# A change to a kernel

A Trainium2 kernel in raw Bass. Each change is traced through the code before it is run; then its result is given, and at the end why.

## The inputs

From the reference program:

~~~python
D_MODEL = 1024
BATCH = 1
SEQ = 512
DEPTH = 2
MEM_LEN = 256
D_FF = 2816
CONV_CH = 256
CONV_W = 31
SC_CH = 256
SC_W = 3
N_HEADS = 8
HEAD_DIM = 64
ATT_W = N_HEADS * HEAD_DIM
IDX_HEADS = 4
IDX_DIM = 64
TOPK_MAX = 256
Q_BLOCK = 128
ROPE_THETA = 10000.0
XA_HEADS = 4
XA_DIM = D_MODEL // XA_HEADS
MIX_W = CONV_CH + SC_CH + ATT_W
SPLIT_SIZES = (CONV_CH, CONV_CH,
               SC_CH, SC_CH, SC_CH,
               ATT_W, ATT_W, ATT_W,
               IDX_HEADS * IDX_DIM, IDX_DIM, IDX_HEADS)
N_IN = sum(SPLIT_SIZES)
SPLIT_POINTS = tuple(int(v) for v in np.cumsum(SPLIT_SIZES)[:-1])
IDX_SCALE = (IDX_HEADS ** -0.5) * (IDX_DIM ** -0.5)
EPS = 1e-6
MLA_HEADS = 4
MLA_NOPE = 128
MLA_ROPE = 64
MLA_V = 128
MLA_Q_RANK = 384
MLA_KV_RANK = 256
MLA_ROPE_BASE = 10000.0
GLA_HEADS = 4
GLA_DK = 32
GLA_DV = 64
GLA_GATE_RANK = 16
GLA_GATE_NORM = 16.0
GLA_CHUNK = 64
RET_HEADS = 4
RET_DK = 32
RET_DV = 64
RET_CHUNK = 64
RET_ROPE_BASE = 10000.0
D_IN = sum(IN_SIZES)
def setup_inputs(seed=0):
    out = dict(first_inputs(seed))
    for name, value in second_inputs(seed + 1).items():
        if name != "x":
            out[name + "_2"] = value
    return out
def setup_inputs(seed=0):
    import zlib
    import numpy as np
    out = dict(_drawn_inputs(seed))
    spreads = {}
    factors = {'ffn1_norm': 3.982,
     'conf_ln_g': 4.667,
     'conf_ln_b': 3.669,
     'xa_norm': 8.0,
     'mem_norm': 8.0,
     'ffn2_norm': 3.561,
     'final_norm': 3.674,
     'mla_q_norm_2': 6.896,
     'mla_out_norm_2': 9.217,
     'gla_b_gate_2': 8.0,
     'gla_out_norm_2': 21.883,
     'ret_out_norm_2': 33.301,
     'ffn_norm_2': 3.228,
     'ffn_conv_b_2': 4.66,
     'final_norm_2': 21.581}
    for name, (base, spread) in spreads.items():
        noise = np.random.default_rng([zlib.crc32(name.encode()), seed]).standard_normal(out[name].shape)
        drawn = base * np.exp(spread * noise) if base else spread * noise
        out[name] = __import__('jax').numpy.asarray(drawn.astype(out[name].dtype))
    for name, factor in factors.items():
        out[name] = (out[name] * factor).astype(out[name].dtype)
    return out
~~~

## The kernel

This version passes the check below. Parts that the changes do not touch are left out, as marked.

~~~python
import numpy as np
import concourse.bass as bass
from concourse import mybir
F32 = mybir.dt.float32
F32R = mybir.dt.float32r
I32 = mybir.dt.int32
U8 = mybir.dt.uint8
ACT = mybir.ActivationFunctionType
ALU = mybir.AluOpType
AXX = mybir.AxisListType.X
P = 128
S = 512
T = S // P
D = 1024
KD = D // P
L = 2
F = 2816
KF = F // P
M = 256
MT = M // P
# ... lines 21 to 26 left out
CONVW = 31
# ... lines 28 to 43 left out
LEAD = 2
FIRST_BLOCK = (0, 4, 7, 9)
# ... lines 46 to 51 left out
class Signal:
    def __init__(self, sem, per_layer, lead):
        self.sem, self.per_layer, self.lead = sem, per_layer, lead
    def __call__(self, layer, n):
        return layer * self.per_layer + (n + self.lead)
class Chunk:
    def __init__(self, stack_start, per_layer, layer, c, i=0):
        self.n = layer * per_layer + i * 2 + (stack_start + c)
        self.half = layer * (per_layer // 2) + i + (stack_start + c) // 2
        self.slot = c % 2
def program(nc, x_in, mem_in, pos_in, par1, par2, convpar, consts, masks, gate_w,
# ... lines 63 to 81 left out
    hh = place("h_hi", [KD, S], F32R)
    yf_at = top[0]
    hl = place("h_lo", [KD, S], F32R)
# ... lines 85 to 95 left out
    p2 = place("params2", [NPAR2])
# ... lines 97 to 225 left out
    bank = [banks[:, i, :] for i in range(8)]
    class Ring:
        raw_in = [nc.alloc_semaphore("ring_raw_in0"), nc.alloc_semaphore("ring_raw_in1")]
        hi = nc.alloc_semaphore("ring_hi")
        split = nc.alloc_semaphore("ring_split")
        done = nc.alloc_semaphore("ring_done")
    leads += [(Ring.split, LEAD), (Ring.done, LEAD)]
# ... lines 233 to 239 left out
    par1_in, par2_in = sig("par1_in", 16), sig("par2_in", 16)
    cpar_in = sig("cpar_in", 16)
    tables2_in = sig("tables2_in", 16 * 8)
    class NormSems:
        sq = sig("norm_squared", 0)
        sum = sig("norm_summed", 0, LEAD)
        spread = sig("norm_spread", 0)
        inv = sig("norm_inverse", 0)
        rstd = sig("norm_rstd", 0)
        dg = sig("norm_diag", 0)
        scaled = sig("norm_scaled", 0)
# ... lines 251 to 257 stand in the diff
            self.spread = Signal(NormSems.spread.sem, 2 * per_norms, 2 * norms)
# ... lines 259 to 275 stand in the diff
        gated = sig("ffn_gated", 0)
        conv = sig("ffn_conv", 0)
        silu = sig("ffn_silu", 0, LEAD)
        act = sig("ffn_act", 0, LEAD)
        act_hi = sig("ffn_act_hi", 0, LEAD)
        act_lo = sig("ffn_act_lo", 0)
    class Ffn:
        def __init__(self, name, norm, before, per):
            self.norm = norm
            self.rstd = Signal(FfnSems.rstd.sem, per, before)
            self.gate = Signal(FfnSems.gate.sem, per * KF, before * KF + LEAD)
            self.gated = Signal(FfnSems.gated.sem, per * KF, before * KF)
            self.conv = Signal(FfnSems.conv.sem, 3 * KF, 0)
            self.silu = Signal(FfnSems.silu.sem, per * KF, before * KF + LEAD)
            self.act = Signal(FfnSems.act.sem, per * KF, before * KF + LEAD)
            self.act_hi = Signal(FfnSems.act_hi.sem, per * KF, before * KF + LEAD)
            self.act_lo = Signal(FfnSems.act_lo.sem, per * KF, before * KF)
            self.x = sig(name + "_x", KD, KD)
# ... lines 294 to 306 left out
    class Attention:
        def __init__(self, heads, outs, before, per):
            self.items, self.outs = heads * T, outs
            def item(s, lead=0):
                return Signal(s.sem, per[0] * T, before[0] * T + lead)
            self.score, self.neg = item(AttentionSems.score), item(AttentionSems.neg)
            self.max, self.exp = item(AttentionSems.max, 4), item(AttentionSems.exp, 4)
            self.inv, self.prob = item(AttentionSems.inv), item(AttentionSems.prob)
            self.turn, self.pt_hi = item(AttentionSems.turn, 4), item(AttentionSems.pt_hi)
            self.pt_lo = item(AttentionSems.pt_lo, LEAD)
            self.out = Signal(AttentionSems.out.sem, per[0], before[0] + LEAD)
            self.y_hi = Signal(AttentionSems.y_hi.sem, per[1], before[1] + 2 * LEAD)
            self.y_lo = Signal(AttentionSems.y_lo.sem, per[1], before[1] + 2 * LEAD)
    ffn1, ffn2, ffn3 = Ffn("ffn1", ffn1norm, 0, 2), Ffn("ffn2", ffn2norm, 1, 2), Ffn("ffn3", ffn3norm, 2 * L, 1)
# ... lines 321 to 343 left out
    wo_x = sig("wo_x", KD, LEAD)
# ... lines 345 to 365 left out
    out2_x = sig("out2_x", KD, LEAD)
    def par1_at(group, k):
        return p1[:, group * KD + k:group * KD + k + 1]
# ... lines 369 to 371 left out
    QN0, KN0, MO0, GB0, GO0, RO0, FN0 = KD, KD + 3, KD + 5, KD + 9, KD + 10, KD + 12, KD + 14
    FIN2 = FN0 + KD
    def f32(ap):
        return ap.bitcast(F32)
# ... lines 376 to 379 left out
    def gate(v, cell):
        v.memset(gate_cells[:, cell:cell + 1], 0.0)
    def load(sp, ch, src, width):
        sp.wait_ge(Ring.split, ch.n + 1)
        sp.dma_start(raw[:, ch.slot, 0:width], src).then_inc(Ring.raw_in[ch.slot], 16)
    def split(g, ch, src, width):
        g.wait_ge(Ring.raw_in[ch.slot], ch.half * 16 + 16)
        g.wait_ge(Ring.done, ch.n + 1)
        g.tensor_tensor(wh[:, ch.slot, 0:width], raw[:, ch.slot, 0:width], one[:, 0:1].to_broadcast([P, width]),
                        ALU.mult).then_inc(Ring.hi, 1)
        g.wait_ge(Ring.hi, ch.n + 1)
        g.tensor_tensor(wl[:, ch.slot, 0:width], raw[:, ch.slot, 0:width], f32(wh[:, ch.slot, 0:width]),
                        ALU.subtract).then_inc(Ring.split, 1)
    def takes_over(eng, ch):
        eng.wait_ge(Ring.split, ch.n + LEAD)
    def split_hi(act, ch):
        act.wait_ge(Ring.raw_in[ch.slot], ch.half * 16 + 16)
        act.wait_ge(Ring.done, ch.n + 1)
        act.activation(wh[:, ch.slot, 0:A], raw[:, ch.slot, 0:A], ACT.Copy).then_inc(Ring.hi, 1)
    def split_lo(v, ch):
        v.wait_ge(Ring.hi, ch.n + 1)
        v.tensor_tensor(wl[:, ch.slot, 0:A], raw[:, ch.slot, 0:A], f32(wh[:, ch.slot, 0:A]), ALU.subtract)\
            .then_inc(Ring.split, 1)
    def stack1_chunks(eng, l, visit, after_inputs=None, shared=True):
        def at(c, i=0):
            return Chunk(0, C1, l, c, i)
# ... lines 406 to 417 left out
        def pairs(first, end):
            with eng.Fori(0, (end - first) // 2) as i:
                for s in range(2):
                    visit(eng, at(61 + first + s, i), mid[l * MIX1_CHUNKS + i * 2 + (first + s), :, :], A)
        pairs(5, 25)
        if after_inputs is not None:
# ... lines 424 to 433 left out
    def stack2_chunks(eng, l, visit):
        def at(c, i=0):
            return Chunk(L * C1, C2, l, c, i)
# ... lines 437 to 442 left out
        with eng.Fori(0, KD) as i:
            for s in range(2):
                visit(eng, at(MIX2_CHUNKS + 2 * KF + s, i), dn3[l * 16 + i * 2 + s, :, :], DN)
    def swap_halves(act, dst, src, half, sem):
# ... lines 447 to 454 stand in the diff
    def norm_act_root(act, n, l):
        act.wait_ge(n.inv.sem, n.inv(l, 2))
        act.activation(st[:, 2, 0:n.tiles], st[:, 1, 0:n.tiles], ACT.Sqrt).then_inc(n.rstd.sem, 1)
    def norm_act_hi(act, n, l, hi_dst, width=S, between=None):
        for k in range(n.k):
            if between is not None:
                between(k)
            act.wait_ge(n.scaled.sem, n.scaled(l, k + 1))
            act.activation(hi_dst(k), hf[:, k % 2, 0:width], ACT.Copy).then_inc(n.hi.sem, 1)
    def norm_dve_sum_tile(v, n, l, k, width=S):
        v.wait_ge(n.sq.sem, n.sq(l, k + 1))
        if k == 0:
            v.tensor_scalar(ssum[:, 0:width], sq[:, 0, 0:width], 1.0, None, ALU.mult).then_inc(n.sum.sem, 1)
        else:
            v.wait_ge(n.sum.sem, n.sum(l, k))
            v.tensor_tensor(ssum[:, 0:width], ssum[:, 0:width], sq[:, k % 2, 0:width], ALU.add)\
                .then_inc(n.sum.sem, 1)
# ... lines 472 to 483 stand in the diff
            .then_inc(n.inv.sem, 1)
        v.wait_ge(n.inv.sem, n.inv(l, 1))
        v.reciprocal(st[:, 1, 0:n.tiles], st[:, 0, 0:n.tiles]).then_inc(n.inv.sem, 1)
    def refine_root(v, root, square, tmp, sem, done):
        v.tensor_tensor(tmp, root, root, ALU.mult).then_inc(sem, 1)
        v.wait_ge(sem, done + 1)
        v.scalar_tensor_tensor(tmp, tmp, -0.5, square, ALU.mult, ALU.mult).then_inc(sem, 1)
        v.wait_ge(sem, done + 2)
        v.scalar_tensor_tensor(root, tmp, 1.5, root, ALU.add, ALU.mult).then_inc(sem, 1)
        v.wait_ge(sem, done + 3)
    def norm_dve_diagonals(v, n, l):
        v.wait_ge(n.rstd.sem, n.rstd(l, 1))
        refine_root(v, st[:, 2, 0:n.tiles], st[:, 0, 0:n.tiles], st[:, 1, 0:n.tiles], n.inv.sem, n.inv(l, 2))
# ... lines 497 to 505 stand in the diff
        for k in range(n.k):
# ... lines 507 to 515 stand in the diff
                    .then_inc(n.scaled.sem, 1)
            if plain_dst is None and k >= 1:
                lo(k - 1)
            if between is not None:
                between(k)
        if plain_dst is None:
            lo(n.k - 1)
    def norm_pe_totals(pe, n, l):
        pe.wait_ge(n.sum.sem, n.sum(l, n.k))
        for t in range(n.tiles):
            mm = pe.matmul(bank[6][:, t:t + 1], ssum[:, t * P:(t + 1) * P], ones[:, 0:1], start=True, stop=True)
        mm.then_inc(n.spread.sem, 1)
    def norm_pe_spread(pe, n, l):
        pe.wait_ge(n.dg.sem, n.dg(l, 1))
        for t in range(n.tiles):
            mm = pe.matmul(bank[7][:, t * P:(t + 1) * P], ones[:, :], dg[:, 0, t, :], start=True, stop=True)
        mm.then_inc(n.spread.sem, 1)
    def norm_act(act, n, l, src, ready, hi_dst=None, width=S):
        norm_act_squares(act, n, l, src, ready, width)
        norm_act_root(act, n, l)
        if hi_dst is not None:
            norm_act_hi(act, n, l, hi_dst, width)
    def norm_dve(v, n, l, src, gain, hi_dst=None, lo_dst=None, plain_dst=None, width=S):
        norm_dve_inverse(v, n, l)
        norm_dve_diagonals(v, n, l)
        norm_dve_scale(v, n, l, src, gain, hi_dst, lo_dst, plain_dst, width)
# ... lines 542 to 544 left out
    def x_tile(k):
        return x[:, k, :]
    def hh_tile(k):
        return hh[:, k, :]
    def hl_tile(k):
        return hl[:, k, :]
    def column_tile(pe, ch, out, k_tiles, m_hi, m_lo, first=0, ready=None):
        for k in range(k_tiles):
            if ready is not None:
                ready(k)
            b = (first + k) * P
            mm = mm3(pe, out, wh[:, ch.slot, b:b + P], wl[:, ch.slot, b:b + P], m_hi(k), m_lo(k),
                     k == 0, k == k_tiles - 1)
        return mm
    def landed(pe, ch):
        pe.wait_ge(Ring.split, ch.n + 1 + LEAD)
# ... lines 561 to 581 stand in the diff
                for half in range(2):
                    ch = at(2 * KF + half, i * 2 + s)
                    landed(pe, ch)
                    pe.wait_ge(f.act_lo.sem, f.act_lo(l, KH * (half + 1)))
                    for k in range(KH):
                        mm = mm3(pe, bank[4 + s][:, :], wh[:, ch.slot, k * P:(k + 1) * P],
# ... lines 588 to 596 stand in the diff
                tile = i * 2 + s
                act.wait_ge(f.gate.sem, f.gate(l, tile + 1))
                if conv:
                    act.wait_ge(f.act.sem, f.act(l, i * 2 + (s - 1)))
                    act.activation(cv[:, s, 0:S], gs[:, s, :], ACT.Identity, bias=cpar[:, bass.ds(tile, 1), 3],
                                   scale=cpar[:, bass.ds(tile, 1), 2]).then_inc(f.conv.sem, 1)
                    act.wait_ge(f.conv.sem, f.conv(l, tile * 3 + 3))
                    act.activation(sg[:, s, :], cv[:, s, 0:S], ACT.Silu).then_inc(f.silu.sem, 1)
                else:
                    act.wait_ge(f.act.sem, f.act(l, i * 2 + (s - 1)))
# ... lines 607 to 614 stand in the diff
        v.tensor_scalar(rstd_rows[:, :], bank[7][:, :], 1.0, None, ALU.mult).then_inc(f.rstd.sem, 1)
        v.wait_ge(f.rstd.sem, f.rstd(l, 1))
        gate(v, 7)
        with v.Fori(0, KF // 2) as i:
            for s in range(2):
                tile = i * 2 + s
                products_done(v, at(0, tile))
                v.tensor_tensor(gs[:, s, :], bank[s][:, :], rstd_rows[:, :], ALU.mult).then_inc(f.gate.sem, 1)
                if conv:
                    for lag in (1, 2):
                        v.wait_ge(f.conv.sem, f.conv(l, tile * 3 + lag))
                        v.scalar_tensor_tensor(cv[:, s, lag:S], gs[:, s, 0:S - lag],
                                               cpar[:, bass.ds(tile, 1), 2 - lag], cv[:, s, lag:S],
                                               ALU.mult, ALU.add).then_inc(f.conv.sem, 1)
                v.wait_ge(f.silu.sem, f.silu(l, tile + 1))
                v.tensor_tensor(sg[:, s, :], sg[:, s, :], rstd_rows[:, :], ALU.mult).then_inc(f.gated.sem, 1)
                products_done(v, at(1, tile))
                v.wait_ge(f.gated.sem, f.gated(l, tile + 1))
                v.wait_ge(f.act_hi.sem, f.act_hi(l, i * 2 + (s - 1)))
                v.tensor_tensor(af[:, s, :], sg[:, s, :], bank[2 + s][:, :], ALU.mult).then_inc(f.act.sem, 1)
                v.wait_ge(f.act_hi.sem, f.act_hi(l, tile + 1))
                v.tensor_tensor(al[:, bass.ds(tile, 1), :], af[:, s, :], f32(ah[:, bass.ds(tile, 1), :]),
                                ALU.subtract).then_inc(f.act_lo.sem, 1)
        def add(d):
# ... lines 639 to 645 stand in the diff
            if s < a.items:
                pe.wait_ge(freed.sem, freed(l, s - NB + 1))
                emit_score(s // T, s % T, bank[score_banks[s % NB]]).then_inc(a.score.sem, 1)
            if AHEAD <= s < a.items + AHEAD:
# ... lines 650 to 661 left out
    def attention_act(act, a, l, scale, unmasked_banks, key_tiles, t_hi, emit_y):
        for s in range(a.items + AHEAD + LAG + 2):
            if s < a.items:
# ... lines 665 to 667 left out
                src = probs[:, s % 4, 0:n]
                if unmasked_banks is not None:
                    src = bank[unmasked_banks[s % len(unmasked_banks)]][:, 0:n]
                act.activation(probs[:, s % 4, 0:n], src, ACT.Exp, bias=small[:, s % 4, 1:2], scale=scale,
                               accum_out=small[:, s % 4, 2:3]).then_inc(a.exp.sem, 1)
            if AHEAD <= s < a.items + AHEAD:
# ... lines 674 to 678 left out
                act.activation(t_hi[h % 2][:, 0:n, t * P:(t + 1) * P],
                               bank[2 + i % 2][:, 0:n * P].rearrange("p (n q) -> p n q", n=n), ACT.Copy)\
# ... lines 681 to 685 left out
    def attention_dve(v, a, l, scale, score_banks, bias_of, key_tiles, t_hi, t_lo, emit_y):
        for s in range(a.items + AHEAD + LAG + 3):
            if s < a.items:
# ... lines 689 to 695 left out
                else:
                    v.tensor_tensor_reduce(probs[:, s % 4, 0:n], scores, bias_of(s % T), 1.0, TAKEN,
                                           ALU.add, ALU.max, small[:, s % 4, 0:1]).then_inc(a.max.sem, 1)
# ... lines 699 to 709 left out
            if AHEAD + 1 <= s <= a.items + AHEAD:
# ... lines 711 to 714 left out
                v.tensor_tensor(t_lo[h % 2][:, 0:n, t * P:(t + 1) * P],
                                bank[2 + i % 2][:, 0:n * P].rearrange("p (n q) -> p n q", n=n),
                                f32(t_hi[h % 2][:, 0:n, t * P:(t + 1) * P]), ALU.subtract).then_inc(a.pt_lo.sem, 1)
# ... lines 718 to 736 left out
    def kv_parts(i):
        if i < 8:
            return km_hi[:, i, :], km_lo[:, i, :], M
        half, mt = (i - 8) // 2, (i - 8) % 2
# ... lines 741 to 745 left out
    def mix1_pe(pe, l):
        norm_pe(pe, mixnorm, l)
        def tile(j, ready=None):
# ... lines 749 to 751 left out
            column_tile(pe, ch, bank[j % 2][:, :], KD, hh_tile, hl_tile, ready=ready).then_inc(Ring.done, 1)
        tile(0, lambda k: pe.wait_ge(mixnorm.lo.sem, mixnorm.lo(l, k + 1)))
        for j in range(1, 4):
            tile(j)
        ch = at1(l)(64)
# ... lines 757 to 760 left out
        mm.then_inc(Ring.done, 1)
# ... lines 762 to 788 left out
        for c in range(4):
# ... lines 790 to 802 left out
            mm.then_inc(Ring.done, 1)
# ... lines 804 to 827 left out
    def short_conv(g, l):
# ... lines 829 to 838 left out
        for lag in range(1, 3):
            first = 4 * lag - 2
# ... lines 841 to 850 left out
    def xat_pe(pe, l):
# ... lines 852 to 864 left out
        for half in range(2):
# ... lines 866 to 877 left out
        for d in range(KD):
# ... lines 879 to 881 left out
            column_tile(pe, ch, bank[d % 2][:, :], KD, hh_tile, hl_tile,
                        ready=lambda k: pe.wait_ge(xanorm.lo.sem, xanorm.lo(l, k + 1))).then_inc(Ring.done, 1)
# ... lines 884 to 905 left out
    def mix1_act(act, l):
# ... lines 907 to 948 left out
        for k in range(2):
            act.wait_ge(ln_y.sem, ln_y(l, k + 1))
            act.activation(acc[:, k, :], acc[:, k, :], ACT.Silu, bias=p1[:, LB0 + k:LB0 + k + 1],
                           scale=p1[:, LG0 + k:LG0 + k + 1]).then_inc(ya.sem, 1)
# ... lines 953 to 966 left out
    def xat_act(act, l):
# ... lines 968 to 970 left out
        def ready(a, k):
            if k == KD - 1:
                takes_over(a, mem_w_chunk(l, 1))
                split_hi(a, mem_w_chunk(l, 1))
            a.wait_ge(out1_x.sem, out1_x(l, k + 1))
        norm_act_squares(act, xanorm, l, x_tile, ready)
        def kv(i):
            if i < 8:
                split_hi(act, mem_w_chunk(l, i + 2))
            hi, _, n = kv_parts(i)
            products_done(act, kv_chunk(l, i))
            act.activation(hi, kv_bank(i)[:, 0:n], ACT.Copy).then_inc(kv_hi.sem, 1)
# ... lines 983 to 987 left out
        norm_act_hi(act, xanorm, l, hh_tile,
                    between=lambda k: split_hi(act, mem_w_chunk(l, 10 + k)) if k < KD - 1 else None)
        for i in range(8, 12):
            kv(i)
        for d in range(KD):
            products_done(act, mid_chunk(l, XQ_CHUNK + d))
            act.activation(qx_hi[:, d, :], bank[d % 2][:, :], ACT.Copy).then_inc(qx_hi_s.sem, 1)
# ... lines 995 to 999 left out
    def rotate(v, raw_tile, swapped, cos, sin, tmp, hi, lo, sem, n, ready):
# ... lines 1001 to 1004 left out
        v.tensor_tensor(tmp[:, 2, :], tmp[:, 0, :], tmp[:, 1, :], ALU.add).then_inc(sem, 1)
        v.wait_ge(sem, n + 3)
        v.tensor_scalar(hi, tmp[:, 2, :], 1.0, None, ALU.mult).then_inc(sem, 1)
        v.wait_ge(sem, n + 4)
        return v.tensor_tensor(lo, tmp[:, 2, :], f32(hi), ALU.subtract)
    def mix1_dve(v, l):
        norm_dve(v, mixnorm, l, x_tile, lambda k: par1_at(1, k), hh_tile, hl_tile)
        v.wait_ge(tab_sin, 2)
        def rope(j):
            hi = ix_hi[:, j, :] if j < 3 else qk_hi[:, j - 3, :]
            lo = ix_lo[:, j, :] if j < 3 else qk_lo[:, j - 3, :]
# ... lines 1016 to 1018 left out
            rotate(v, raw_tile, swapped, cos1[:, :], sin1[:, :], rt, hi, lo, rope1.sem,
                   rope1(l, 5 * j), lambda: v.wait_ge(swap1[j].sem, swap1[j](l, 64))).then_inc(rope1.sem, 1)
        v.memset(xpad[:, :, 0:CONVW - 1], 0.0).then_inc(glu.sem, 1)
        for k in range(2):
            first = k * (CONVW + 1)
# ... lines 1024 to 1026 left out
            for j in range(CONVW):
                w = p1[:, CW0 + 2 * j + k:CW0 + 2 * j + k + 1]
                part = acc[:, k, :] if j % 2 == 0 else rt[:, k, :]
# ... lines 1030 to 1032 left out
                elif j == 1:
                    v.tensor_scalar(part, xpad[:, k, 1:1 + S], w, None, ALU.mult).then_inc(conv1.sem, 1)
                else:
                    v.wait_ge(conv1.sem, conv1(l, first + j - 1))
                    v.scalar_tensor_tensor(part, xpad[:, k, j:j + S], w, part, ALU.mult, ALU.add).then_inc(conv1.sem, 1)
            v.wait_ge(conv1.sem, conv1(l, first + CONVW))
            v.tensor_tensor(acc[:, k, :], acc[:, k, :], rt[:, k, :], ALU.add).then_inc(conv1.sem, 1)
# ... lines 1040 to 1055 left out
        for t in range(1, T):
            diag = bias[:, BIAS_AT[t] + t * P:BIAS_AT[t] + (t + 1) * P]
            v.tensor_tensor(diag, diag, causal[:, 3 * P:S], ALU.add).then_inc(cut.sem, 1)
# ... lines 1059 to 1081 left out
        v.tensor_scalar(asig[:, 0, :], bank[3][:, :], 1.0 / 256, 1e-5, ALU.mult, ALU.add).then_inc(ln_inv.sem, 1)
# ... lines 1083 to 1109 left out
    def xat_dve(v, l):
        def mem_lo(k):
            v.wait_ge(mhi.sem, mhi(l, k + 1))
            v.tensor_tensor(mh_lo[:, k, :], mf[:, k % 2, :], f32(mh_hi[:, k, :]), ALU.subtract).then_inc(mlo.sem, 1)
        for k in range(KD):
            v.wait_ge(mlo.sem, mlo(l, max(k - 1, 0)))
            v.tensor_scalar(mf[:, k % 2, :], memn[:, k, :], par1_at(3, k), None, ALU.mult).then_inc(mscaled.sem, 1)
# ... lines 1117 to 1119 left out
        def add_mix(d):
            products_done(v, mid_chunk(l, OUT_CHUNK + d))
            v.tensor_tensor(x[:, d, :], x[:, d, :], bank[d % 2][:, :], ALU.add).then_inc(out1_x.sem, 1)
            if d == KD - 1:
                split_lo(v, mem_w_chunk(l, 1))
        add_tiles(v, add_mix, xanorm, l)
        def kv(i):
            if i < 8:
                split_lo(v, mem_w_chunk(l, i + 2))
            hi, lo, n = kv_parts(i)
            v.wait_ge(kv_hi.sem, kv_hi(l, i + 1))
            v.tensor_tensor(lo, kv_bank(i)[:, 0:n], f32(hi), ALU.subtract).then_inc(kv_lo.sem, 1)
        for i in range(4):
            kv(i)
        norm_dve_inverse(v, xanorm, l)
        norm_dve_diagonals(v, xanorm, l)
        for i in range(4, 8):
            kv(i)
        norm_dve_scale(v, xanorm, l, x_tile, lambda k: par1_at(2, k), hh_tile, hl_tile,
                       between=lambda k: split_lo(v, mem_w_chunk(l, 10 + k)) if k < KD - 1 else None)
        for i in range(8, 12):
            kv(i)
        for d in range(KD):
            v.wait_ge(qx_hi_s.sem, qx_hi_s(l, d + 1))
            v.tensor_tensor(qx_lo[:, d, :], bank[d % 2][:, :], f32(qx_hi[:, d, :]), ALU.subtract)\
                .then_inc(qx_lo_s.sem, 1)
        def out_lo(h):
            for e in range(2):
                v.wait_ge(xat.y_hi.sem, xat.y_hi(l, 2 * h + e + 1))
                v.tensor_tensor(hl[:, 2 * h + e, :], bank[4 + 2 * (h % 2) + e][:, :], f32(hh[:, 2 * h + e, :]),
                                ALU.subtract).then_inc(xat.y_lo.sem, 1)
        attention_dve(v, xat, l, 256 ** -0.5, XSCORE_BANKS, None, lambda t: MT, xpt_hi, xpt_lo, out_lo)
# ... lines 1152 to 1158 stand in the diff
        return j if j < 11 else j + 4
    VZ_CHUNK, U_CHUNK, OUT2_CHUNK = 11, 19, 24
    U_BANK = (0, 1, 2, 3, 0, 1, 4, 5, 6, 7, 2, 3, 0, 1)
    QK = DK ** -0.5
# ... lines 1163 to 1179 left out
    def mix2_pe(pe, l):
        norm_pe(pe, attnorm, l)
        def tile(j):
            ch = mix2_chunk(l, z_chunk(j))
            landed(pe, ch)
            pe.wait_ge(z_ev.sem, z_ev(l, j - 1))
            column_tile(pe, ch, bank[j % 2][:, :], KD, hh_tile, hl_tile,
                        ready=lambda k: pe.wait_ge(attnorm.lo.sem, attnorm.lo(l, k + 1))).then_inc(Ring.done, 1)
# ... lines 1188 to 1194 left out
        for c in range(4):
            ch = mix2_chunk(l, VZ_CHUNK + c)
            landed(pe, ch)
            for kk in range(2):
                for t in range(T):
                    rows = slice(t * P, (t + 1) * P)
                    mm = mm3(pe, bank[2 + t][:, :], hh[:, 2 * c + kk, rows], hl[:, 2 * c + kk, rows],
                             wh[:, ch.slot, kk * S:(kk + 1) * S], wl[:, ch.slot, kk * S:(kk + 1) * S],
                             c == 0 and kk == 0, c == 3 and kk == 1)
            mm.then_inc(Ring.done, 1)
# ... lines 1205 to 1211 left out
        pe.wait_ge(cqnorm.scaled.sem, cqnorm.scaled(l, 3))
# ... lines 1213 to 1227 left out
        pe.wait_ge(cknorm.scaled.sem, cknorm.scaled(l, 2))
# ... lines 1229 to 1253 left out
        pe.wait_ge(cqnorm.lo.sem, cqnorm.lo(l, 3))
        for c in range(3):
# ... lines 1256 to 1262 left out
            mm.then_inc(Ring.done, 1)
        pe.wait_ge(cknorm.lo.sem, cknorm.lo(l, 2))
        pe.wait_ge(gla_y.sem, gla_y(l, MH))
        ch = mix2_chunk(l, U_CHUNK + 3)
        landed(pe, ch)
        for e in range(4):
            mm = column_tile(pe, ch, bank[4 + e][:, :], 2, lambda k: ck_hi[:, k, :], lambda k: ck_lo[:, k, :],
                             first=2 * e)
        mm.then_inc(Ring.done, 1)
        ch = mix2_chunk(l, U_CHUNK + 4)
# ... lines 1273 to 1279 left out
        mm.then_inc(Ring.done, 1)
# ... lines 1281 to 1318 left out
        for d in range(KD):
            ch = mix2_chunk(l, OUT2_CHUNK + d)
            landed(pe, ch)
            pe.wait_ge(out2_x.sem, out2_x(l, d - 1))
            column_tile(pe, ch, bank[d % 2][:, :], KD, hh_tile, hl_tile,
                        ready=lambda k: pe.wait_ge(hs_lo.sem, hs_lo(l, k + 1))).then_inc(Ring.done, 1)
    def mix2_act(act, l):
        norm_act(act, attnorm, l, x_tile, lambda a, k: a.wait_ge(ffn3.x.sem, ffn3.x(l, k + 1 - KD)), hh_tile)
        def evict(j):
# ... lines 1328 to 1331 left out
            act.activation(dst, bank[j % 2][:, :], ACT.Silu if j >= 11 else ACT.Copy).then_inc(z_ev.sem, 1)
# ... lines 1333 to 1359 left out
        def decay_exp(n):
            if n < 7:
                act.wait_ge(lev_d.sem, lev_d(l, 2 * n + 2))
                src = diff[:, n % 2, :]
            else:
                act.wait_ge(lev_d.sem, lev_d(l, 15))
                src = diff[:, 1, :] if n == 7 else cum[:, :]
            if n >= 2:
                act.wait_ge(lev_q.sem, lev_q(l, 2 * (min(n, 7) - 1)))
            act.activation(edec[:, n % 2, :], src, ACT.Exp, scale=1.0 / 16).then_inc(lev_e.sem, 1)
        def branch_out(h, tile, done, evicted_sig):
            r = head_rows(h)
            act.wait_ge(done.sem, done(l, h + 1))
            act.activation(yf[r, tile + h // 2, :], bank[4 + h][r, :], ACT.Copy).then_inc(evicted_sig.sem, 1)
# ... lines 1374 to 1379 left out
        act.activation(etot[:, :], cum[:, P - 1:S:P], ACT.Exp, scale=1.0 / 16).then_inc(etot_s.sem, 1)
        for n, (a, c) in enumerate(FAR):
            act.wait_ge(far_ps.sem, far_ps(l, n + 1))
            act.activation(pair[:, FIRST_BLOCK[a] + c - a, :, :],
                           score_banks(n), ACT.Copy).then_inc(far_at.sem, 1)
        for h in range(MH):
            branch_out(h, 4, gla_out, gla_y)
        for i in range(14):
            products_done(act, u_chunk(l, i))
            dst = qr_raw[:, i - 4, :] if i in (4, 5) else u_parts(i)[0]
            act.activation(dst, bank[U_BANK[i]][:, :], ACT.Copy).then_inc(u_hi.sem, 1)
# ... lines 1391 to 1393 left out
        def out_plain(h):
            act.activation(yf[:, h, :], bank[4 + h % 2][:, :], ACT.Copy).then_inc(mla.y_hi.sem, 1)
# ... lines 1396 to 1404 left out
        for k in range(KD):
# ... lines 1406 to 1409 left out
            act.activation(hh[:, k, :], hf[:, k % 2, :], ACT.Copy).then_inc(hs_hi.sem, 1)
    def mix2_dve(v, l):
# ... lines 1412 to 1414 left out
        v.tensor_scalar(zb[:, 0, :], bank[7][:, :], p2[:, GB0:GB0 + 1], None, ALU.add).then_inc(gk_dve.sem, 1)
# ... lines 1416 to 1419 left out
        for e in range(2):
# ... lines 1421 to 1426 left out
            v.tensor_tensor(rqk[:, e, :], rt[:, 0, :], rt[:, 1, :], ALU.add).then_inc(rrope.sem, 1)
# ... lines 1428 to 1435 left out
        v.tensor_tensor_scan(cum[:, :], scanmask[:, :], zb[:, 0, :], 0.0, ALU.mult, ALU.add).then_inc(gk_dve.sem, 1)
# ... lines 1437 to 1450 left out
        def level(lv):
            if lv < 7:
# ... lines 1453 to 1456 left out
                v.tensor_tensor(diff[:, lv % 2, :].rearrange("p (n b) -> p n b", b=size), blocks, middle,
                                ALU.subtract).then_inc(lev_d.sem, 1)
# ... lines 1459 to 1475 left out
        for a in range(T):
            last = v.memset(pair[:, FIRST_BLOCK[a], :, :], 0.0)
        last.then_inc(zero_at.sem, 1)
        v.wait_ge(zero_at.sem, zero_at(l, 1))
        for lv in range(LEVELS):
# ... lines 1481 to 1492 left out
            if lv == 5:
                tiles = cum[:, :].rearrange("p (n b) -> p n b", b=P)
# ... lines 1495 to 1506 left out
        for i in range(14):
            hi, lo = u_parts(i)
            v.wait_ge(u_hi.sem, u_hi(l, i + 1))
            if i in (4, 5):
                e = i - 4
                rotate(v, qr_raw[:, e, :], qr_swap[:, e, :], mcos[:, :], msin[:, :], rt, hi, lo, qrrope.sem,
                       qrrope(l, 4 * e), lambda: v.wait_ge(qrswap_s[e].sem, qrswap_s[e](l, 64)))\
                    .then_inc(u_lo.sem, 1)
            else:
                v.tensor_tensor(lo, bank[U_BANK[i]][:, :], f32(hi), ALU.subtract).then_inc(u_lo.sem, 1)
# ... lines 1517 to 1519 left out
        v.tensor_scalar(st[:, 0, 0:16], bank[6][:, 0:16], 1.0 / 128, 1e-6, ALU.mult, ALU.add).then_inc(hs_var.sem, 1)
        v.tensor_scalar(st[:, 0, 16:48], bank[6][:, 16:48], 1.0 / 64, 1e-6, ALU.mult, ALU.add).then_inc(hs_var.sem, 1)
# ... lines 1522 to 1525 left out
        def diagonals(k):
            v.wait_ge(hs_bc.sem, hs_bc(l, k - 1))
            for e in range(4 if k < 4 else 8):
                c = 4 * k + e if k < 4 else 16 + 8 * (k - 4) + e
                last = v.tensor_scalar(dg[:, k % 2, e, :], ident[:, :], st[:, 2, c:c + 1], None, ALU.mult)
            last.then_inc(hs_dg.sem, 1)
# ... lines 1532 to 1534 left out
        for k in range(KD):
            if k + 1 < KD:
                diagonals(k + 1)
            gain = p2[:, out_gain(k):out_gain(k) + 1]
            v.wait_ge(hs_bc.sem, hs_bc(l, k + 1))
            v.wait_ge(hs_hi.sem, hs_hi(l, k - 1))
            v.scalar_tensor_tensor(hf[:, k % 2, :], yf[:, k, :], gain, bank[2 + k % 2][:, :], ALU.mult, ALU.mult)\
                .then_inc(hs_n.sem, 1)
            v.wait_ge(hs_n.sem, hs_n(l, k + 1))
            if k >= 4:
                v.tensor_tensor(hf[:, k % 2, :], hf[:, k % 2, :], gates[:, k - 4, :], ALU.mult).then_inc(hs_g.sem, 1)
                v.wait_ge(hs_g.sem, hs_g(l, k - 3))
            v.wait_ge(hs_hi.sem, hs_hi(l, k + 1))
            v.tensor_tensor(hl[:, k, :], hf[:, k % 2, :], f32(hh[:, k, :]), ALU.subtract).then_inc(hs_lo.sem, 1)
# ... lines 1549 to 1555 stand in the diff
        return lambda c, i=0: Chunk(0, C1, l, 61 + MIX1_CHUNKS + c, i)
    def ffn3_at(l):
        return lambda c, i=0: Chunk(L * C1, C2, l, MIX2_CHUNKS + c, i)
    CONST_LOADS = 7
    with nc.Block() as block:
        @block.sync
        def _(sp):
# ... lines 1563 to 1572 left out
            with sp.Fori(0, L) as l:
                sp.wait_ge(ffn1.norm.hi.sem, ffn1.norm.hi(l, 0))
                sp.dma_start(p1[:, :], par1[l, :, :]).then_inc(par1_in.sem, 16)
                stack1_chunks(sp, l, load)
            with sp.Fori(0, L) as l:
                sp.wait_ge(finalnorm.scaled.sem, finalnorm.scaled(0, KD))
                sp.wait_ge(ffn3.x.sem, ffn3.x(l, 0))
                sp.dma_start(p2[:, :], par2[l, :, :]).then_inc(par2_in.sem, 16)
# ... lines 1581 to 1589 left out
            for k in range(KD):
                sp.wait_ge(endnorm.scaled.sem, endnorm.scaled(0, k + 1))
# ... lines 1592 to 1594 left out
        def _(g):
# ... lines 1596 to 1600 left out
            with g.Fori(0, L) as l:
                stack1_chunks(g, l, split, short_conv, shared=False)
            with g.Fori(0, L) as l:
                stack2_chunks(g, l, split)
        @block.scalar
        def _(act):
            act.wait_ge(led, len(leads))
            act.wait_ge(x_in_sem, 32)
            norm_act(act, memnorm, 0, lambda k: memn[:, k, :], lambda a, k: None, width=M)
            for e in range(2):
                act.wait_ge(tab, 17)
# ... lines 1612 to 1627 stand in the diff
            v.memset(ones[:, :], 1.0).then_inc(setup, 1)
            v.wait_ge(led, len(leads))
            v.wait_ge(consts_in, 16 * CONST_LOADS)
            v.wait_ge(x_in_sem, 32)
            norm_dve_sum(v, memnorm, 0, M)
            norm_dve(v, memnorm, 0, lambda k: memn[:, k, :], None, plain_dst=lambda k: memn[:, k, :], width=M)
# ... lines 1634 to 1641 left out
            step(v.tensor_scalar(turns, ang, 1.0 / (2 * PI), ROUND, ALU.mult, ALU.add))
            step(v.tensor_scalar(turns, turns, -ROUND, None, ALU.add))
            for part in TWO_PI_PARTS:
                step(v.scalar_tensor_tensor(ang, turns, -part, ang, ALU.mult, ALU.add))
            over = rbuf[:, 1, :]
            step(v.tensor_scalar(over, ang, PI / 2, -2 * PI, ALU.is_gt, ALU.mult))
            step(v.tensor_scalar(turns, ang, PI, -PI, ALU.min, ALU.max))
            step(v.tensor_scalar(turns, turns, cols[:, 1:2], None, ALU.mult))
            step(v.tensor_scalar(ang, ang, PI / 2, None, ALU.add))
            step(v.tensor_tensor(ang, ang, over, ALU.add))
# ... lines 1652 to 1664 stand in the diff
            with v.Fori(0, L) as l:
                v.wait_ge(par2_in.sem, par2_in(l, 16))
                v.wait_ge(cpar_in.sem, cpar_in(l, 16))
                mix2_dve(v, l)
                ffn_dve(v, ffn3, l, ffn3_at(l), lambda k: p2[:, FN0 + k:FN0 + k + 1], True, 1.0, attnorm, l + 1)
            norm_dve(v, endnorm, 0, x_tile, lambda k: p2[:, FIN2 + k:FIN2 + k + 1], plain_dst=x_tile)
        @block.tensor
        def _(pe):
# ... lines 1673 to 1675 left out
            norm_pe(pe, memnorm, 0)
            with pe.Fori(0, L) as l:
                ffn_pe(pe, ffn1, l, ffn1_at(l))
                mix1_pe(pe, l)
                xat_pe(pe, l)
                ffn_pe(pe, ffn2, l, ffn2_at(l))
            norm_pe(pe, finalnorm, 0)
            with pe.Fori(0, L) as l:
                mix2_pe(pe, l)
                ffn_pe(pe, ffn3, l, ffn3_at(l))
            norm_pe(pe, endnorm, 0)
# ... lines 1687 to 1725 left out
def layouts(inputs):
# ... lines 1727 to 1735 left out
    def gate_up(g, u):
        return np.concatenate([np.stack([col_chunks(g[l]), col_chunks(u[l])], axis=1).reshape(2 * KF, P, A)
                               for l in range(L)])
# ... lines 1739 to 1801 left out
~~~

## The check

Each version is built for the chip and then run in the instruction-level simulator with its race detector on. The run must end, and the outputs must be finite and agree with the reference within bounds. A version can fail by a data race, a semaphore race, a deadlock, NaN or inf, wrong values, a read of memory that it has not written, or a refusal by the build. The simulator fills memory that was never written with NaN and refuses most reads of bytes that still belong to an earlier tile.

## Change 1, to the kernel above

~~~diff
--- before.py
+++ after.py
@@ -251,7 +251,8 @@
         hi = sig("norm_hi", 0, LEAD)
         lo = sig("norm_lo", 0, LEAD)
     class Norm:
-        def __init__(self, k, norms, tiles_before, parts_before, per_norms=0, per_tiles=0, tiles=T):
+        def __init__(self, k, norms, tiles_before, parts_before, scaled_before, per_norms=0, per_tiles=0, per_scaled=0,
+                     tiles=T):
             self.k, self.tiles = k, tiles
             self.sq = Signal(NormSems.sq.sem, per_tiles, tiles_before)
             self.sum = Signal(NormSems.sum.sem, per_tiles, tiles_before + LEAD)
@@ -259,17 +260,19 @@
             self.inv = Signal(NormSems.inv.sem, 5 * per_norms, 5 * norms)
             self.rstd = Signal(NormSems.rstd.sem, per_norms, norms)
             self.dg = Signal(NormSems.dg.sem, per_norms, norms)
-            self.scaled = Signal(NormSems.scaled.sem, per_tiles, tiles_before)
+            self.scaled = Signal(NormSems.scaled.sem, per_scaled, scaled_before)
             self.hi = Signal(NormSems.hi.sem, per_tiles, parts_before + LEAD)
             self.lo = Signal(NormSems.lo.sem, per_tiles, parts_before + LEAD)
-    memnorm = Norm(KD, 0, 0, 0, tiles=MT)
+    memnorm = Norm(KD, 0, 0, 0, 0, tiles=MT)
     N1, N2 = 4 * KD, 2 * KD + 3 + 2
-    ffn1norm, mixnorm, xanorm, ffn2norm = [Norm(KD, 1 + i, KD * (1 + i), KD * i, 4, N1) for i in range(4)]
-    finalnorm = Norm(KD, 1 + 4 * L, KD + N1 * L, 0)
+    W1, W2 = 2 * KD, KD + 3 + 2
+    ffn1norm, mixnorm, xanorm, ffn2norm = [
+        Norm(KD, 1 + i, KD * (1 + i), KD * i, KD + KD * scaled, 4, N1, W1) for i, scaled in enumerate((0, 0, 1, 2))]
+    finalnorm = Norm(KD, 1 + 4 * L, KD + N1 * L, 0, KD + W1 * L)
     attnorm, cqnorm, cknorm, ffn3norm = [
-        Norm(k, 2 + 4 * L + i, 2 * KD + N1 * L + before, N1 * L + before, 4, N2)
+        Norm(k, 2 + 4 * L + i, 2 * KD + N1 * L + before, N1 * L + before, 2 * KD + W1 * L + before, 4, N2, W2)
         for i, (k, before) in enumerate([(KD, 0), (3, KD), (2, KD + 3), (KD, KD + 5)])]
-    endnorm = Norm(KD, 2 + 8 * L, 2 * KD + (N1 + N2) * L, 0)
+    endnorm = Norm(KD, 2 + 8 * L, 2 * KD + (N1 + N2) * L, 0, 2 * KD + (W1 + W2) * L)
     class FfnSems:
         rstd = sig("ffn_rstd", 0)
         gate = sig("ffn_gate", 0, LEAD)
@@ -447,8 +450,8 @@
         for b in range(0, P, 2 * half):
             act.dma_start(dst[b:b + half], src[b + half:b + 2 * half]).then_inc(sem, 16)
             act.dma_start(dst[b + half:b + 2 * half], src[b:b + half]).then_inc(sem, 16)
-    def norm_act_squares(act, n, l, src, ready, width=S):
-        for k in range(n.k):
+    def norm_act_squares(act, n, l, src, ready, width=S, first=0, end=None):
+        for k in range(first, n.k if end is None else end):
             ready(act, k)
             act.wait_ge(n.sum.sem, n.sum(l, max(k - 1, 0)))
             act.activation(sq[:, k % 2, 0:width], src(k), ACT.Square).then_inc(n.sq.sem, 1)
@@ -472,12 +475,13 @@
     def norm_dve_sum(v, n, l, width=S):
         for k in range(n.k):
             norm_dve_sum_tile(v, n, l, k, width)
-    def add_tiles(v, add, n, l):
+    def add_tiles(v, add, n, l, last=True):
         for d in range(KD):
             add(d)
             if d >= 1:
                 norm_dve_sum_tile(v, n, l, d - 1)
-        norm_dve_sum_tile(v, n, l, KD - 1)
+        if last:
+            norm_dve_sum_tile(v, n, l, KD - 1)
     def norm_dve_inverse(v, n, l):
         v.wait_ge(n.spread.sem, n.spread(l, 1))
         v.tensor_scalar(st[:, 0, 0:n.tiles], bank[6][:, 0:n.tiles], 1.0 / (n.k * P), 1e-6, ALU.mult, ALU.add)\
@@ -497,9 +501,8 @@
         for t in range(n.tiles):
             last = v.tensor_scalar(dg[:, 0, t, :], ident[:, :], st[:, 2, t:t + 1], None, ALU.mult)
         last.then_inc(n.dg.sem, 1)
-    def norm_dve_scale(v, n, l, src, gain, hi_dst, lo_dst, plain_dst=None, width=S, between=None, normed=True):
-        if normed:
-            v.wait_ge(n.spread.sem, n.spread(l, 2))
+    def norm_dve_scale(v, n, l, src, gain, hi_dst, lo_dst, plain_dst=None, width=S, between=None):
+        v.wait_ge(n.spread.sem, n.spread(l, 2))
         def lo(k):
             v.wait_ge(n.hi.sem, n.hi(l, k + 1))
             v.tensor_tensor(lo_dst(k), hf[:, k % 2, 0:width], f32(hi_dst(k)), ALU.subtract).then_inc(n.lo.sem, 1)
@@ -507,9 +510,7 @@
             if plain_dst is None:
                 v.wait_ge(n.lo.sem, n.lo(l, max(k - 1, 0)))
             out = hf[:, k % 2, 0:width] if plain_dst is None else plain_dst(k)
-            if not normed:
-                v.tensor_scalar(out, src(k), gain(k), None, ALU.mult).then_inc(n.scaled.sem, 1)
-            elif gain is None:
+            if gain is None:
                 v.tensor_tensor(out, src(k), bank[7][:, 0:width], ALU.mult).then_inc(n.scaled.sem, 1)
             else:
                 v.scalar_tensor_tensor(out, src(k), gain(k), bank[7][:, 0:width], ALU.mult, ALU.mult)\
@@ -561,21 +562,23 @@
     def products_done(eng, ch):
         eng.wait_ge(Ring.done, ch.n + 1 + LEAD)
     def ffn_pe(pe, f, l, at):
-        def gate_up(i, s, first=0):
-            for part, ps, freed in ((0, 0, f.gate), (1, 2, f.act)):
-                ch = at(part, i * 2 + (s + first))
-                landed(pe, ch)
-                pe.wait_ge(freed.sem, freed(l, i * 2 + (s + first - 1)))
-                column_tile(pe, ch, bank[ps + s][:, :], KD, hh_tile, hl_tile,
-                            ready=lambda k: pe.wait_ge(f.norm.lo.sem, f.norm.lo(l, k + 1)))\
-                    .then_inc(Ring.done, 1)
+        def project(part, i, s, first=0):
+            ps, freed = ((0, f.gate), (2, f.act))[part]
+            ch = at(part, i * 2 + (s + first))
+            landed(pe, ch)
+            pe.wait_ge(freed.sem, freed(l, i * 2 + (s + first - 1)))
+            column_tile(pe, ch, bank[ps + s][:, :], KD, hh_tile, hl_tile,
+                        ready=lambda k: pe.wait_ge(f.norm.lo.sem, f.norm.lo(l, k + 1))).then_inc(Ring.done, 1)
+        project(0, 0, 0)
         norm_pe_totals(pe, f.norm, l)
-        gate_up(0, 0)
+        project(1, 0, 0)
         norm_pe_spread(pe, f.norm, l)
-        gate_up(0, 1)
+        for part in range(2):
+            project(part, 0, 1)
         with pe.Fori(0, KF // 2 - 1) as i:
             for s in range(2):
-                gate_up(i, s, first=2)
+                for part in range(2):
+                    project(part, i, s, first=2)
         with pe.Fori(0, KD // 2) as i:
             for s in range(2):
                 pe.wait_ge(f.x.sem, f.x(l, i * 2 + (s - 1)))
@@ -588,9 +591,12 @@
                                  wl[:, ch.slot, k * P:(k + 1) * P], ah[:, KH * half + k, :], al[:, KH * half + k, :],
                                  half == 0 and k == 0, half == 1 and k == KH - 1)
                     mm.then_inc(Ring.done, 1)
-    def ffn_act(act, f, l, at, ready, conv):
-        norm_act_squares(act, f.norm, l, x_tile, ready)
-        norm_act_hi(act, f.norm, l, hh_tile)
+    def ffn_act(act, f, l, gain, ready, conv):
+        norm_act_squares(act, f.norm, l, x_tile, ready, end=KD - 1)
+        ready(act, KD - 1)
+        for k in range(KD):
+            act.activation(hh[:, k, :], x[:, k, :], ACT.Copy, scale=gain(k)).then_inc(f.norm.hi.sem, 1)
+        norm_act_squares(act, f.norm, l, x_tile, ready, first=KD - 1)
         norm_act_root(act, f.norm, l)
         with act.Fori(0, KF // 2) as i:
             for s in range(2):
@@ -607,8 +613,12 @@
                     act.activation(sg[:, s, :], gs[:, s, :], ACT.Silu).then_inc(f.silu.sem, 1)
                 act.wait_ge(f.act.sem, f.act(l, tile + 1))
                 act.activation(ah[:, bass.ds(tile, 1), :], af[:, s, :], ACT.Copy).then_inc(f.act_hi.sem, 1)
-    def ffn_dve(v, f, l, at, gain, conv, half, next_norm, next_l):
-        norm_dve_scale(v, f.norm, l, x_tile, gain, hh_tile, hl_tile, normed=False)
+    def ffn_dve(v, f, l, at, gain, conv, half, next_norm, next_l, sum_last=True):
+        for k in range(KD):
+            v.wait_ge(f.norm.hi.sem, f.norm.hi(l, k + 1))
+            v.scalar_tensor_tensor(hl[:, k, :], x[:, k, :], gain(k), f32(hh[:, k, :]), ALU.mult, ALU.subtract)\
+                .then_inc(f.norm.lo.sem, 1)
+        norm_dve_sum_tile(v, f.norm, l, KD - 1)
         norm_dve_inverse(v, f.norm, l)
         norm_dve_diagonals(v, f.norm, l)
         v.wait_ge(f.norm.spread.sem, f.norm.spread(l, 2))
@@ -639,7 +649,7 @@
             products_done(v, at(2 * KF + 1, d))
             v.scalar_tensor_tensor(x[:, d, :], bank[4 + d % 2][:, :], half, x[:, d, :], ALU.mult, ALU.add)\
                 .then_inc(f.x.sem, 1)
-        add_tiles(v, add, next_norm, next_l)
+        add_tiles(v, add, next_norm, next_l, last=sum_last)
     def attention_pe(pe, a, l, emit_score, score_banks, freed, key_tiles, emit_out, emptied):
         NB = len(score_banks)
         for s in range(a.items + AHEAD + LAG + 1):
@@ -1152,7 +1162,7 @@
         def add_cross(d):
             products_done(v, mid_chunk(l, XO_CHUNK + d))
             v.tensor_tensor(x[:, d, :], x[:, d, :], bank[d % 2][:, :], ALU.add).then_inc(wo_x.sem, 1)
-        add_tiles(v, add_cross, ffn2norm, l)
+        add_tiles(v, add_cross, ffn2norm, l, last=False)
     def mix2_chunk(l, m):
         return Chunk(L * C1, C2, l, m)
     def z_chunk(j):
@@ -1549,7 +1559,7 @@
         def add_mix(d):
             products_done(v, mix2_chunk(l, OUT2_CHUNK + d))
             v.tensor_tensor(x[:, d, :], x[:, d, :], bank[d % 2][:, :], ALU.add).then_inc(out2_x.sem, 1)
-        add_tiles(v, add_mix, ffn3norm, l)
+        add_tiles(v, add_mix, ffn3norm, l, last=False)
     def ffn1_at(l):
         return lambda c, i=0: Chunk(0, C1, l, c, i)
     def ffn2_at(l):
@@ -1612,16 +1622,17 @@
                 act.activation((cos1, sin1)[e][:, :], rt[:, 2, :] if e == 0 else rbuf[:, 0, :], ACT.Sin)\
                     .then_inc(tab_sin, 1)
             with act.Fori(0, L) as l:
-                ffn_act(act, ffn1, l, ffn1_at(l), lambda a, k: a.wait_ge(ffn2.x.sem, ffn2.x(l, k + 1 - KD)), False)
+                act.wait_ge(par1_in.sem, par1_in(l, 16))
+                ffn_act(act, ffn1, l, lambda k: par1_at(0, k), lambda a, k: a.wait_ge(ffn2.x.sem, ffn2.x(l, k + 1 - KD)), False)
                 mix1_act(act, l)
                 xat_act(act, l)
-                ffn_act(act, ffn2, l, ffn2_at(l), lambda a, k: a.wait_ge(wo_x.sem, wo_x(l, k + 1)), False)
+                ffn_act(act, ffn2, l, lambda k: par1_at(4, k), lambda a, k: a.wait_ge(wo_x.sem, wo_x(l, k + 1)), False)
             norm_act(act, finalnorm, 0, x_tile, lambda a, k: a.wait_ge(ffn2.x.sem, ffn2.x(L - 1, k + 1)))
             act.wait_ge(finalnorm.scaled.sem, finalnorm.scaled(0, KD))
             with act.Fori(0, L) as l:
                 mix2_act(act, l)
                 act.wait_ge(cpar_in.sem, cpar_in(l, 16))
-                ffn_act(act, ffn3, l, ffn3_at(l), lambda a, k: a.wait_ge(out2_x.sem, out2_x(l, k + 1)), True)
+                ffn_act(act, ffn3, l, lambda k: p2[:, FN0 + k:FN0 + k + 1], lambda a, k: a.wait_ge(out2_x.sem, out2_x(l, k + 1)), True)
             norm_act(act, endnorm, 0, x_tile, lambda a, k: a.wait_ge(ffn3.x.sem, ffn3.x(L - 1, k + 1)))
         @block.vector
         def _(v):
@@ -1652,13 +1663,16 @@
             step(v.tensor_scalar(ang, ang, PI, -PI, ALU.min, ALU.max))
             while steps[0] < 17:
                 step(v.memset(over[:, 0:1], 0.0))
-            norm_dve_sum(v, ffn1norm, 0)
+            for k in range(KD - 1):
+                norm_dve_sum_tile(v, ffn1norm, 0, k)
             with v.Fori(0, L) as l:
                 v.wait_ge(par1_in.sem, par1_in(l, 16))
                 ffn_dve(v, ffn1, l, ffn1_at(l), lambda k: par1_at(0, k), False, 0.5, mixnorm, l)
                 mix1_dve(v, l)
                 xat_dve(v, l)
-                ffn_dve(v, ffn2, l, ffn2_at(l), lambda k: par1_at(4, k), False, 0.5, ffn1norm, l + 1)
+                ffn_dve(v, ffn2, l, ffn2_at(l), lambda k: par1_at(4, k), False, 0.5, ffn1norm, l + 1,
+                        sum_last=False)
+            norm_dve_sum_tile(v, finalnorm, 0, KD - 1)
             norm_dve(v, finalnorm, 0, x_tile, lambda k: p1[:, FIN1 + k:FIN1 + k + 1], plain_dst=x_tile)
             v.wait_ge(finalnorm.scaled.sem, finalnorm.scaled(0, KD))
             norm_dve_sum(v, attnorm, 0)
~~~

### Trace

1. The hunks, in order.
- `Norm` gains `scaled_before`/`per_scaled`, so the `norm_scaled` semaphore is renumbered for the norms after memnorm.
- `norm_act_squares` gains `first`/`end`. `add_tiles` gains `last`. `norm_dve_scale` loses `normed`.
- `ffn_pe`: `gate_up` becomes `project(part, ...)`, and `norm_pe_totals` (bank 6) now sits between the gate and up products of tile 0.
- `ffn_act`: squares 0..6, then eight Copies `hh = x*gain`, then square 7, then the root.
- `ffn_dve`: `hl = x*gain - hh` directly from x, then sum tile 7. `hf` is unused in these steps.
- Callers: `last=False` before each FFN, a new `par1_in` wait on ACT, gains from p1/p2, seven initial sums, and a separate final sum for `finalnorm`.

2. `scaled` counts. FFN norms no longer increment it. memnorm gives 8. Each first-stack layer gives mixnorm 8 plus xanorm 8, so W1 = 16. The constructor gives mixnorm base 8, xanorm 16, and ffn2norm 24, which nothing printed uses. finalnorm base is 8+32 = 40. attnorm base is 16+32 = 48, cqnorm 56, cknorm 59, and W2 = 8+3+2 = 13. endnorm is 48+26 = 74. These match the increments: 40 before finalnorm, 48 before attnorm. The printed waits on `scaled` name finalnorm, endnorm, cqnorm, cknorm, or the generic ACT path for mixnorm, xanorm and attnorm. The counts agree.

3. Squares and sums, entering ffn2. `xat_dve` adds x tile d and then sums d-1, so sums 0..6 are done there. ACT square k waits `sum(l, max(k-1,0))`: k=0 and 1 wait for none, k=3 for two, k=6 for five. Sum 6 waits `sq` count 7, which ACT gives in its first batch. ACT then waits `ready(act, 7)`, given by the last add, which precedes sum 6 on DVE. The Copies wait for nothing further. Square 7 waits six sums, which exist. DVE waits `hi` 1..8, then sum 7 waits `sq` 8, incremented after the Copies, and `sum` 7. No cycle.

4. Does every norm get exactly eight sums? ffn1norm at l=0 has seven before the loop and one in `ffn_dve`. At l=1 it has seven from ffn2's `add_tiles(..., last=False)` and one in `ffn_dve`. After the last layer, ffn2 issues seven under `ffn1norm, l+1`: its base 8+32*2 = 72 equals finalnorm's 8+64 = 72, and the added tile 7 completes it. mixnorm, xanorm, attnorm and endnorm keep `last=True` or a full sum. ffn3norm gets seven in `mix2_dve` and one in `ffn_dve`. All of these are eight; `cqnorm` gets three and `cknorm` two.

5. PE order. `project(0,0,0)` takes chunk 0, then totals, then `project(1,0,0)` takes chunk 1, then spread, then tile 1 parts 0 and 1. The loop takes tile `i*2+s+2`: i=0 gives 2 and 3, i=10 gives 22-23 halved over KF=22, so its last trip is i=9 with 20 and 21. Ring order stays gate, up, gate, up. Banks are 0+s and 2+s as before. Totals wait `sum` 8. DVE reaches sum 7 after its `lo` steps, which depend only on ACT. ACT's root then waits `inv` 2, from DVE after totals. The chain runs forward.

6. Can the earlier `hh` write on ACT meet an old reader? Formerly each Copy waited `scaled`. Now it follows `ready(act, 7)`. In ffn2 that is `wo_x` full, incremented after `products_done` for the last XO chunk, so the PE's reads of `hh` are finished. In ffn3, `out2_x` full follows the last OUT2 product. In ffn1 at l=1, ffn2.x full follows the down products, which are later than all gate/up reads. `hl` is written only after `hi`, so it inherits this order.

7. ffn1 at l=0: `ffn2.x(0, k+1-KD)` is met by the lead. ACT has already passed `x_in_sem`, `tab` 17 and its own Sin instructions, and now `par1_in`. DVE's table writes are all counted in those 17 steps. Whether setup scratch shares bytes with `hh` is in omitted placement lines. The printed table writes precede the Copies through `tab`, so nothing printed leaves them open.

8. New reader of p1/p2 on ACT: is the DMA ordered first? ffn1 and ffn2 follow `act.wait_ge(par1_in.sem, par1_in(l, 16))`. ffn3 has no `par2_in` wait on ACT. But the Copies follow `out2_x(l, KD)`, which DVE increments in layer l after `v.wait_ge(par2_in.sem, ...)`. The order is transitive and holds.

9. Overwriting p1 is the sharper question. SP waits `ffn1.norm.hi(l, 0)`: at l=1 that is all of ffn2's `hi` from layer 0. Previously DVE's gain reads preceded `hi`. Now `scalar_tensor_tensor(hl..., gain(k), ...)` reads `par1_at(4, k)` after `hi`, so this wait alone does not protect tile 7's read. SP, however, first issued the layer's remaining loads. The last load, chunk n, waits `Ring.split` n+1, which with lead 2 means chunk n-2 has been split. That split waits `Ring.done` n-1, which with lead 2 means chunk n-4 is consumed. ffn2 occupies the last 60 chunks (44 gate/up, 16 down), so n-4 is a down chunk. PE reached it only after `project` waited `lo` 8. DVE's eight reads are therefore complete, and so is anything earlier. The race closes through the ring, not through `hi`.

10. p2 reload: SP waits `ffn3.x(l, 0)`, which at l=1 means all x additions of layer 0, later than both new p2 readers. Deadlock at `par1_in`? SP at l=1 needs only ffn2's `hi` and ring progress in layer 0, both earlier than ACT's wait. No cycle. The second increment is ordered after ACT's first wait, so values 16 and 32 do not mix.

11. x, `hf` and `sq` reuse. ACT and DVE only read x until the down adds, and those follow `products_done` after `lo` 8, hence after ACT's Copies. Square 7's read of x precedes sum 7 through `sq`. In the next norm, `hf` slot 0 is written after `lo(l, 0)`, the total of all earlier lows; earlier ACT reads of `hf` were awaited by DVE through `hi`, `act_hi` or `hs_hi`. `sq` slot 1 for tile 7 waits sum 6 tiles, covering tile 5. Clean.

12. Values and legality. The ACT Copy computes gain*x into F32R. The Trainium skill (ScalarE: Activation LUTs) gives the affine scale as an immediate or a `[128,1]` pointer, and the gains are `[P,1]` SBUF slices. It does not say that Copy is an exception, though Copy gets special operand handling in the back end, a small residual doubt. DVE computes `(x*gain) - hh`, the correct residual in sign and order. Both inputs are full-partition SBUF tensors, so they start in one quadrant. Removing `normed` leaves printed callers unaffected, and the new `ffn_act` argument order matches all three calls.

13. Weighing: no certain or possible fault was found in the printed lines. The riskiest new access is DVE's late read of `par1_at(4, k)` against the next p1 DMA, closed by `sp.wait_ge(Ring.split, ch.n + 1)` together with the split's `Ring.done` wait and the PE's `lo` wait. The remaining doubt is the pointer scale on Copy and unseen placement. The forecast is a pass.

Verdict before the run: it passes the check (chance of passing: 88 in 100).

### Result

The version deadlocked.

~~~text
DeadlockException: Deadlock detected!
simulate(): machine quiescent with 8 timeline(s) still parked — deadlock:
  Core 0: PE waits for DVE, DVE waits for ACT, ACT waits for SP, SP waits for PL, PL waits for PE.
  The program has branches, so an instruction said to be still to come may never run.
  Core 0: PE is stuck at I-14041 (FusedRegOps, just before kernel.py:380): ffn2_x (Sem146) is 10 and must be >= 11. DVE I-5724 (TensorScalarPtr, kernel.py:650) adds 1 on each pass of its loop, and DVE is stuck in that loop at I-5734; 7 more instructions would add to it.
  Core 0: DVE is stuck at I-5734 (TensorScalarPtr, kernel.py:470): norm_squared (Sem116) is 40 and must be >= 41. ACT I-1336 (Activation, kernel.py:457) adds 1 on each pass of its loop, and ACT is stuck in that loop at I-13892; 68 more instructions would add to it.
  Core 0: ACT is stuck at I-13892 (FusedRegOps, just before kernel.py:457): par1_in (Sem112) is 16 and must be >= 32. SP I-191 (DMACopy, kernel.py:1585) adds 16 on each pass of its loop, and SP is stuck in that loop at I-13846.
  Core 0: SP is stuck at I-13846 (FusedRegOps, just before kernel.py:387): ring_split (Sem103) is 182 and must be >= 183. PL I-813 (TensorTensor, kernel.py:394) adds 1 on each pass of its loop, and PL is stuck in that loop at I-1158; 43 more instructions would add to it.
  Core 0: PL is stuck at I-1158 (TensorTensor, kernel.py:391): ring_done (Sem104) is 180 and must be >= 181. PE I
~~~

## Trying a fix

ACT is stuck in layer 1 at the new `act.wait_ge(par1_in.sem, par1_in(l, 16))`, with `par1_in` at 16 of 32. It stands before ffn1's squares, which layer 0's ffn2 additions need. `norm_squared` is 40 (memnorm and four layer-0 norms, 8 each); DVE needs 41 for tile 0. DVE has added two tiles, so `ffn2_x` is 8 + 2 = 10, and PE's fifth down tile needs 11. PL waits for `ring_done` 181 and SP for `ring_split` 183, so SP never leaves layer 0's loads to issue the `par1` DMA. PE's own `ring_done` line is cut off. Only the Copies read the gains: the wait belongs after squares 0 to 6, still before the first Copy. ffn3 has no such new wait.

~~~diff
--- before.py
+++ after.py
@@ -595,4 +595,6 @@
         norm_act_squares(act, f.norm, l, x_tile, ready, end=KD - 1)
         ready(act, KD - 1)
+        if not conv:
+            act.wait_ge(par1_in.sem, par1_in(l, 16))
         for k in range(KD):
             act.activation(hh[:, k, :], x[:, k, :], ACT.Copy, scale=gain(k)).then_inc(f.norm.hi.sem, 1)
@@ -1623,5 +1625,4 @@
                     .then_inc(tab_sin, 1)
             with act.Fori(0, L) as l:
-                act.wait_ge(par1_in.sem, par1_in(l, 16))
                 ffn_act(act, ffn1, l, lambda k: par1_at(0, k), lambda a, k: a.wait_ge(ffn2.x.sem, ffn2.x(l, k + 1 - KD)), False)
                 mix1_act(act, l)
~~~

Squares 0 to 6 let DVE finish sums 0 to 6 less the deferred tile and all eight additions, so PE, PL and SP leave layer 0 and the `par1` DMA runs before the Copies need it. ffn2 repeats a wait already met; the next increment still follows its `hi` counts. No count or space changes. Remaining risks are a race or wrong value beyond the deadlock, such as `hh` against bytes placed in left-out lines. A pass is likely. Chance of passing: 87 in 100.

The patched version passed the check.

The run confirms that the deadlock is gone and finds no fault behind it; the patched version was not run on a chip. The patch cures the order and keeps the change's design. "Only the Copies read the gains" is true of ACT's instructions in `ffn_act`; DVE reads `gain(k)` too, behind its own `par1_in` wait. In "sums 0 to 6 less the deferred tile", nothing is to be taken off: all seven sums finish there, and the deferred tile is tile 7.

## Why change 1 failed

The deciding rule is program order: ACT's wait holds back everything that ACT is given after it. Before the change, the printed `par1_in` wait in this loop was on DVE, after `add_tiles` of the previous layer, so ACT's squares needed no parameters. A chip would hang too (not run); the Trainium skill's page on debugging hangs names unsatisfiable semaphore waits as a cause.

The trace in hindsight. Step 10 asked the right question, "Deadlock at `par1_in`?", and closed it with "SP at l=1 needs only ffn2's `hi` and ring progress in layer 0, both earlier than ACT's wait." The ring half of that is false. Step 9 had just derived that the last load of the layer needs chunk n-4 consumed, which is the second half of down tile 5, counted from 0; the run stopped one tile earlier, at tile 4. PE starts that tile after `f.x` shows four adds. `add(3)` follows the sums of tiles 0 and 1, and each waits `n.sq.sem` from the next norm. Step 3 traced those sums and squares for ffn2's own entry, but not for `ffn1norm, l + 1`, where the new wait stands in front.

Step 12's doubt about a pointer scale on Copy did not bear on the result: the patched version keeps those Copies. Steps 2 and 4 recount correctly, step 4 for the norms it lists.

To carry over. When a wait is added at the top of a loop body, here for a per-layer parameter DMA, list what the waiting engine does after it that other engines still need to finish the previous pass, and trace whether whatever meets the wait, here SP's DMA, can be reached without it.
